# A change to a kernel

A Trainium2 kernel in raw Bass. Each change is traced through the code before it is run; then its result is given, and at the end why.

## The inputs

From the reference program:

~~~python
D_MODEL = 2048
BATCH = 1
SEQ = 256
DEPTH = 2
D_MIX = D_MODEL
ATTN_WIDTH = D_MIX // 2
ATTN_HEAD_DIM = 128
ATTN_HEADS = ATTN_WIDTH // ATTN_HEAD_DIM
ROPE_DIM = ATTN_HEAD_DIM // 4
ROPE_THETA = 500000.0
MOBA_BLOCK = 256
MOBA_TOPK = 3
Q_CHUNK = 16
SSD_WIDTH = D_MIX - ATTN_WIDTH
SSD_HEAD_DIM = 64
SSD_HEADS = SSD_WIDTH // SSD_HEAD_DIM
SSD_GROUPS = 2
SSD_STATE = 128
SSD_CONV = 4
SSD_CHUNK = 128
CONV_DIM = SSD_WIDTH + 2 * SSD_GROUPS * SSD_STATE
IN_DIM = 3 * ATTN_WIDTH + SSD_WIDTH + CONV_DIM + SSD_HEADS
D_FF = 4 * D_MODEL
NORM_EPS = 1e-6
kernel_name = "hymba_moba_ssd_sandwich_trunk"
_drawn_inputs = setup_inputs
def setup_inputs(seed: int = 0) -> dict:
    key = jax.random.key(seed)
    ks = jax.random.split(key, 18)
    f32 = jnp.float32
    def normal(k, shape, scale):
        return jax.random.normal(k, shape, f32) * scale
    def gain(k, shape):
        return 1.0 + 0.05 * jax.random.normal(k, shape, f32)
    x = jax.random.normal(ks[0], (BATCH, SEQ, D_MODEL), f32)
    offset = jax.random.randint(ks[1], (BATCH, 1), 0, 4096, dtype=jnp.int32)
    positions = offset + jnp.arange(SEQ, dtype=jnp.int32)[None, :]
    dt_init = jnp.exp(jax.random.uniform(ks[9], (DEPTH, SSD_HEADS), f32,
                                         math.log(1e-3), math.log(1e-1)))
    dt_bias = dt_init + jnp.log(-jnp.expm1(-dt_init))
    a_log = jnp.log(jax.random.uniform(ks[10], (DEPTH, SSD_HEADS), f32, 1.0, 16.0))
    return {
        "x": x,
        "positions": positions,
        "pre_mix_norm": gain(ks[2], (DEPTH, D_MODEL)),
        "post_mix_norm": gain(ks[3], (DEPTH, D_MODEL)),
        "pre_mlp_norm": gain(ks[4], (DEPTH, D_MODEL)),
        "post_mlp_norm": gain(ks[5], (DEPTH, D_MODEL)),
        "w_in": normal(ks[6], (DEPTH, D_MODEL, IN_DIM), D_MODEL ** -0.5),
        "conv_w": normal(ks[7], (DEPTH, SSD_CONV, CONV_DIM), SSD_CONV ** -0.5),
        "conv_b": normal(ks[8], (DEPTH, CONV_DIM), 0.01),
        "dt_bias": dt_bias,
        "a_log": a_log,
        "d_skip": gain(ks[11], (DEPTH, SSD_HEADS)),
        "attn_out_norm": gain(ks[12], (DEPTH, ATTN_WIDTH)),
        "ssd_out_norm": gain(ks[13], (DEPTH, SSD_WIDTH)),
        "w_out": normal(ks[14], (DEPTH, D_MIX, D_MODEL), D_MIX ** -0.5),
        "w_up": normal(ks[15], (DEPTH, D_MODEL, D_FF), D_MODEL ** -0.5),
        "w_down": normal(ks[16], (DEPTH, D_FF, D_MODEL), D_FF ** -0.5),
    }
def setup_inputs(seed=0):
    import zlib
    import numpy as np
    out = dict(_drawn_inputs(seed))
    spreads = {}
    factors = {'conv_b': 6.096}
    for name, (base, spread) in spreads.items():
        noise = np.random.default_rng([zlib.crc32(name.encode()), seed]).standard_normal(out[name].shape)
        drawn = base * np.exp(spread * noise) if base else spread * noise
        out[name] = __import__('jax').numpy.asarray(drawn.astype(out[name].dtype))
    for name, factor in factors.items():
        out[name] = (out[name] * factor).astype(out[name].dtype)
    return out
~~~

## The kernel

This version passes the check below. Parts that the changes do not touch are left out, as marked.

~~~python
# ... lines 1 to 4 stand in the diff
ALU = mybir.AluOpType
ACT = mybir.ActivationFunctionType
AX = mybir.AxisListType
F32 = mybir.dt.float32
F32R = mybir.dt.float32r
I32 = mybir.dt.int32
BF16 = mybir.dt.bfloat16
P = 128
DEPTH, D, SEQ, DFF = 2, 2048, 256, 8192
TT = SEQ // P
KT = D // P
HEADS, DH, ROPE, THETA = 8, 128, 32, 500000.0
HALF = ROPE // 2
AW = HEADS * DH
SH, SP_, SG, SN, TAPS = 16, 64, 2, 128, 4
SW = SH * SP_
# ... lines 21 to 23 left out
RING = 4
CK = 2
CB = 512
NC = KT // CK
W = CK * CB
WARM = 12
AHEAD = 3
B_XBC, B_Q, B_K, B_V, B_Z, B_OUT, B_MLP = 0, 3, 5, 7, 9, 11, 15
QUARTERS = 4
QB = DFF // QUARTERS // CB
NB = B_MLP + QUARTERS * 2 * QB
MIX_SLOTS = B_MLP * NC
COL_Q, COL_K, COL_V, COL_Z, COL_XBC = 0, AW, 2 * AW, 3 * AW, 3 * AW + SW
COL_DT = COL_XBC + CONV
NCT = CONV // P
G_MIX, G_MLP, G_ATTN, G_SSD = 0, KT, 2 * KT, 2 * KT + AW // P
G_TAP = G_SSD + SW // P
G_BIAS = G_TAP + TAPS * NCT
# ... lines 42 to 69 left out
NORM_BEFORE = {AHEAD: (0, 1), AHEAD + 1: (2, 3)}
NORM_BEHIND = {AHEAD + 2: (4,), AHEAD + 3: (5,), AHEAD + 4: (6,), AHEAD + 5: (7,)}
def is_first(q, i):
    return type(q) is int and type(i) is int and q == 0 and i == 0
def leaves(b):
    return NC * (b + 1) + AHEAD - 1
def trunk(nc, x, positions, pre_mix_norm, post_mix_norm, pre_mlp_norm, post_mlp_norm, w_in, conv_w,
          conv_b, dt_bias, a_log, d_skip, attn_out_norm, ssd_out_norm, w_out, w_up, w_down, out):
    ctx = ExitStack()
    with ctx:
        def sb(name, shape, dt=F32):
            return ctx.enter_context(nc.sbuf_tensor(name, shape, dt))
        raw = sb("raw", [P, RING, W])
        w_hi = sb("w_hi", [P, RING, W], F32R)
        w_lo = sb("w_lo", [P, RING, W], F32R)
        x_sb = sb("x_sb", [P, TT, D])
        a_both = sb("a_both", [P, KT, 2, SEQ], F32R)
        u_hi = sb("u_hi", [P, KT, SEQ], F32R)
        u_lo = sb("u_lo", [P, KT, SEQ], F32R)
        ybuf = sb("ybuf", [P, TT * D])
        xbcT = sb("xbcT", [P, NCT, SEQ])
# ... lines 91 to 94 left out
        convr = sb("convr", [P, 2, 2, TAPS - 1 + SEQ])
        wk = sb("wk", [P, 4, CB])
        cbm = sb("cbm", [P, TT * SG, P])
        wdt_both = sb("wdt_both", [P, 2 * KT * SH + P - 2 * SH], F32R)
# ... lines 99 to 104 left out
        cosT = sb("cosT", [ROPE, SEQ])
        sinT = sb("sinT", [ROPE, SEQ])
        inv_row = sb("inv_row", [P, SEQ])
# ... lines 108 to 124 left out
        wide = [ctx.enter_context(nc.psum_tensor(f"wide{i}", [P, 4, CB], F32)) for i in range(2)]
        acc = [[wide[0][:, 2 * i + j] for j in range(2)] for i in range(2)]
        M = [wide[1][:, i] for i in range(4)]
        down_acc = [acc[1], [M[2], M[3]]]
        a_hi, a_lo = a_both[:, :, 0], a_both[:, :, 1]
        qk = ybuf[:, :].rearrange("p (h s) -> p h s", s=SEQ)
# ... lines 131 to 134 left out
        rope_t = convr[0:ROPE, 0, :, TAPS - 1:]
        wdt = wk[:, 3, 0:KT * SH].rearrange("p (k n) -> p k n", n=SH)
        dtT = wk[:, 0, 0:SEQ]
        wdt_parts = wdt_both[:, 0:2 * KT * SH].rearrange("p (k a n) -> p k a n", a=2, n=SH)
# ... lines 139 to 141 left out
        tab_pos, tab_angle, tab_turn, tab_sin = (tab[:, i * SEQ:(i + 1) * SEQ] for i in range(1, 5))
# ... lines 143 to 149 left out
        diag = wk[:, 1, 0:SEQ].rearrange("p (t n) -> p t n", t=TT)
        junk = cbm[:, :, :].rearrange("p a n -> p (a n)")
        up_banks = 2 * QB * QUARTERS
        per = dict(
            hi_ready=NB * NC,
            split_done=NB * NC,
            mm_done=NB * NC,
            x_ready=16,
            xT_mm=16, xT_hi=16, xT_ready=16,
            x_ms=1, x_inv=1,
# ... lines 160 to 165 stand in the diff
            sega_hi=8, sega_ready=8, seg_mm=8, sege_ready=8, segm_ready=8, yd_mm=8, yoff_mm=2,
            y_added=4, yoff_mul=2, yoff_added=2,
            rope_swapped=8, rope_mul=8, rope_cos=8, rope_ready=8,
            score_mm=4, nmax_ready=4, probs_ready=4, pt_mm=4, pt_a=4, pt_v=4, pv_mm=4, attn_out=4,
            attn_ms=1, attn_inv=1, attn_ready=1, attnT_mm=4, attnT_hi=4, attnT_ready=4,
# ... lines 171 to 181 left out
        sem = {n: ctx.enter_context(nc.semaphore(n)) for n in per}
        raw_landed = [ctx.enter_context(nc.semaphore(f"raw_landed{s}")) for s in range(RING)]
        acc_free = [ctx.enter_context(nc.semaphore(f"acc_free{i}")) for i in range(2)]
        names = ["const_step", "const_ready", "ident_ready", "prm_landed", "out_norms_landed", "row_landed", "row_ready", "pos_landed",
                 "table_step", "table_angle", "table_sin", "table_ready", "prm_mm", "prm_copied",
                 "out_landed"]
        x_landed = [ctx.enter_context(nc.semaphore(f"x_landed{c}")) for c in range(4)]
        once = {n: ctx.enter_context(nc.semaphore(n)) for n in names}
        def upto(name, l, n):
# ... lines 191 to 204 stand in the diff
            n = SH // SG
            return a[:, g * n:(g + 1) * n].unsqueeze(2).broadcast_to([P, n, SP_])
        def four(a):
            return a.rearrange("p (h n) -> p h n", h=4)
        block = ctx.enter_context(nc.Block())
# ... lines 210 to 214 left out
            engine.dma_start(probs[r0:r0 + n, 0:DEPTH * P].rearrange("r (l n) -> r l n", n=P),
                             a.rearrange("l (r n) -> r l n", n=P)).then_inc(once[landed], 16)
        @block.sync
        def _(sp):
            def load(b, c, src):
# ... lines 220 to 234 stand in the diff
                    with sp.Fori(0, QB) as i:
                        load_block(l * NB + q * (2 * QB) + i + B_MLP, w_up, l, 0, q * (QB * CB) + i * CB)
                    with sp.Fori(0, QB) as i:
                        load_block(l * NB + q * (2 * QB) + i + (B_MLP + QB), w_down, l, q * (QB * CB), i * CB)
            for c in range(AHEAD):
                load(DEPTH * NB, c, w_in[0, c * CK * P:(c + 1) * CK * P, COL_XBC:COL_XBC + CB])
            for c in range(4):
                for t in range(TT):
                    sp.wait_ge(*upto("x_ready", DEPTH, 2 * c + t + 1))
                    sp.dma_start(out[0, t * P:(t + 1) * P, c * CB:(c + 1) * CB],
                                 x_sb[:, t, c * CB:(c + 1) * CB]).then_inc(once["out_landed"], 16)
            for s in range(RING):
                sp.wait_ge(raw_landed[s], 16 * (2 * DEPTH * NB + (1 if s < AHEAD else 0)))
            sp.wait_ge(once["out_landed"], 16 * 4 * TT)
        @block.gpsimd
        def _(pool):
            step, ready = once["const_step"], once["const_ready"]
            pool.memset(ident[:], 0.0).then_inc(step, 1)
            pool.memset(sq[:], 0.0).then_inc(sem["mm_done"], RING)
            pool.memset(ysq[:], 0.0).then_inc(acc_free[0], 2)
            pool.memset(minus_half[:], -0.5).then_inc(acc_free[1], 2)
# ... lines 256 to 272 left out
            pool.memset(convr[:, :, :, 0:TAPS - 1], 0.0).then_inc(ready, 1)
# ... lines 274 to 292 left out
            pool.tensor_copy(wdt_both[:, 2 * KT * SH:], wdt_w).then_inc(ready, 1)
# ... lines 294 to 296 left out
            pool.tensor_scalar(cosT[:], tab_turn, -2.0, 1.0, ALU.mult, ALU.add).then_inc(once["table_ready"], 1)
# ... lines 298 to 301 left out
            with pool.Fori(0, DEPTH) as l:
# ... lines 303 to 305 left out
                pool.wait_ge(sem["mm_done"], RING + chunk(l * NB, 0))
                pool.dma_start(wdt, w_in[bass.ds(l, 1), :, COL_DT:COL_DT + SH]
# ... lines 308 to 339 left out
                pool.wait_ge(*upto("xT_ready", l, 16))
                pool.tensor_copy(row[:].rearrange("p i n -> p (i n)"),
                                 row_all[:].rearrange("p l i n -> p (l i n)")[:, bass.ds(l * (3 * SH) + 3 * SH, 3 * SH)])
                pool.tensor_copy(prm[:], prm_next[:].rearrange("p l n -> p (l n)")[:, bass.ds(l * NPRM, NPRM)])\
# ... lines 344 to 346 left out
        def _(act):
            act.dma_start(tab_pos.bitcast(I32), positions[0].partition_broadcast(ROPE))\
                .then_inc(once["pos_landed"], 16)
            load_parameters(act, "prm_landed", G_MIX, KT, pre_mix_norm)
            load_parameters(act, "prm_landed", G_MLP, KT, pre_mlp_norm)
            load_x(act, 0)
            act.wait_ge(sem["split_done"], RING)
            act.activation(tab_first, mx[0:ROPE, :], ACT.Sin).then_inc(once["table_sin"], 1)
            def round_hi(b, c):
                act.wait_ge(raw_landed[c % RING], (b * (NC // RING) + c // RING + 1) * 16)
                act.wait_ge(sem["mm_done"], chunk(b, c) + 1)
                act.activation(w_hi[:, c % RING], raw[:, c % RING], ACT.Copy).then_inc(sem["hi_ready"], 1)
            round_hi(0, 0)
            act.wait_ge(once["prm_mm"], DEPTH)
            act.activation(prm[:], M[2][:, 0:NPRM], ACT.Copy).then_inc(sem["prm_ready"], 1)
# ... lines 362 to 367 left out
            with act.Fori(0, DEPTH) as l:
# ... lines 369 to 374 left out
                def load_gain(gains):
                    act.dma_start(zg[:], gains[bass.ds(l, 1)].rearrange("a n -> (a n)").partition_broadcast(P))\
                        .then_inc(sem["gain_landed"], 16)
                def x_hi(n, j, gain):
                    act.wait_ge(*upto("xT_mm", l, 8 * n + j + 1))
                    for kk in range(2):
                        k = 2 * j + kk
                        ins = act.activation(a_hi[:, k], M[j % 4][:, kk * SEQ:(kk + 1) * SEQ], ACT.Copy,
# ... lines 383 to 388 left out
                def norm_turn(n, slot, gain, split):
# ... lines 390 to 394 left out
                    if AHEAD <= slot < AHEAD + 4:
                        x_squares(n, slot - AHEAD)
                def to_hi(name, n, j, bank, gain):
                    act.wait_ge(*upto(name + "_mm", l, n))
                    for kk in range(2):
                        k = 2 * j + kk
                        ins = act.activation(u_hi[:, k], M[bank][:, kk * SEQ:(kk + 1) * SEQ], ACT.Copy,
                                             scale=prm[:, gain + k:gain + k + 1])
                    ins.then_inc(sem[name + "_hi"], 1)
                act.wait_ge(*upto("prm_ready", l, 1))
# ... lines 405 to 410 stand in the diff
                    if slot == leaves(0):
                        act.wait_ge(*upto("diag_mm", l, 1))
                        act.activation(inv_row[:], M[0][:, 0:SEQ], ACT.Copy).then_inc(sem["inv_row_ready"], 1)
                    if slot == AD_DT:
                        act.wait_ge(*upto("dt_abs", l, 1))
# ... lines 416 to 422 left out
                    for i in range(3):
                        if slot == leaves(i) + 3:
                            act.wait_ge(*upto("conv_step", l, 16 * (i + 1)))
                            act.activation(xbcT[:, 4 * i:4 * i + 4], xbcT[:, 4 * i:4 * i + 4], ACT.Silu)\
                                .then_inc(sem["silu_ready"], 1)
                    for i in range(TT * SG):
                        if slot == AD_XTOK + i:
                            t, g = divmod(i, SG)
                            act.wait_ge(*upto("xtok_mm", l, i + 1))
                            act.activation(x_tok[:, t, g * CB:(g + 1) * CB], M[i][:], ACT.Copy)\
                                .then_inc(sem["xtok_ready"], 1)
                    if slot == AD_CB:
                        act.wait_ge(*upto("btok_mm", l, 1))
                        act.activation(b_tok[:].rearrange("p g n -> p (g n)"), M[0][:, 0:SG * SN], ACT.Copy)\
                            .then_inc(sem["btok_ready"], 1)
                    if slot == AD_STATE:
                        act.wait_ge(*upto("state_mm", l, 1))
                        act.activation(wk[:, 2], M[0][:], ACT.Copy)
                        act.activation(wk[:, 3], M[3][:], ACT.Copy).then_inc(sem["state_ready"], 1)
# ... lines 442 to 447 left out
                    for p in range(4):
# ... lines 449 to 459 left out
                        if slot == AD_PT[p]:
                            act.wait_ge(*upto("pt_mm", l, p + 1))
                            act.activation(probsT[:, 0:3 * P], M[1][:, 0:3 * P], ACT.Copy).then_inc(sem["pt_a"], 1)
                    for i in range(2):
                        if slot == leaves(B_V + i):
                            act.wait_ge(*through(l, B_V + i))
                            for t in range(TT):
                                act.activation(v_tok[:, t, i * CB:(i + 1) * CB], acc[(B_V + i) % 2][t][:], ACT.Copy,
                                               scale=st[:, X_INV, t:t + 1]).then_inc(acc_free[(B_V + i) % 2], 1)
                    for g in range(SG):
                        if slot == leaves(B_Z + g):
                            act.wait_ge(*through(l, B_Z + g))
                            for t in range(TT):
                                act.activation(zs[:, t, g * CB:(g + 1) * CB], acc[(B_Z + g) % 2][t][:], ACT.Silu,
                                               scale=st[:, X_INV, t:t + 1]).then_inc(acc_free[(B_Z + g) % 2], 1)
                        if slot == leaves(B_Z + g) + 1:
# ... lines 476 to 492 left out
                    for i in range(4):
                        if slot == leaves(B_OUT + i):
                            for t in range(TT):
                                first = (i, t) == (3, 0)
                                act.wait_ge(*(upto("tile_done", l, 1) if first else through(l, B_OUT + i)))
                                a = acc[(B_OUT + i) % 2][t]
                                square(a[:], ysq[:, t, i:i + 1])
                def up_pair(q, i):
                    for j in range(2):
# ... lines 502 to 509 left out
                        if first:
                            assert squares[0] == SQ_X1
                            act.wait_ge(*left(l, B_MLP - 1, 2))
                            load_gain(post_mlp_norm)
                        act.wait_ge(sem["mm_done"], RING + chunk(b + 1, 0))
# ... lines 515 to 518 left out
                        for k in range(2):
                            n = q * (2 * QB) + i * 4 + (2 * j + k)
                            act.wait_ge(*upto("u_sq", l, n + 3))
                            u = u_hi[:, 8 * i + 4 * j + 2 * k:8 * i + 4 * j + 2 * k + 2] if type(i) is int else \
                                u_hi[:, bass.ds(i * 8 + (4 * j + 2 * k), 2)]
                            act.activation(u.rearrange("p k s -> p (k s)"), wk[:, 2 + k], ACT.Copy)\
                                .then_inc(sem["u_hi_ready"], 1)
                def down_pair(q, i):
                    for j in range(2):
                        b = l * NB + q * (2 * QB) + i * 2 + (B_MLP + QB + j)
                        for c in range(AHEAD, NC):
                            round_hi(b, c)
                        for c in range(AHEAD):
# ... lines 532 to 540 left out
                with act.Fori(0, QUARTERS - 1) as q:
                    with act.Fori(0, QB // 2) as i:
                        down_pair(q, i)
                    with act.Fori(0, QB // 2) as i:
# ... lines 545 to 549 left out
        def _(pe):
# ... lines 551 to 556 left out
            def take(b, c):
                pe.wait_ge(sem["split_done"], RING + 1 + chunk(b, c))
            def token_chunk(c, banks, s_hi, s_lo, tile_first=False):
                for i in range(CK * TT):
                    kk, t = (i % CK, i // CK) if tile_first else (i // TT, i % TT)
                    k = c * CK + kk
                    wh, wl = (w[:, c % RING, kk * CB:(kk + 1) * CB] for w in (w_hi, w_lo))
                    o = banks[t]
# ... lines 565 to 567 left out
                    ins = pe.matmul(o, sl, wh, start=False, stop=(k == KT - 1))
                    if tile_first and i == CK - 1:
                        ins.then_inc(sem["tile_done"], 1)
                ins.then_inc(sem["mm_done"], 1)
            def feature_chunk(c, par, lo_ready=None):
                def o(m):
                    return acc[par][m // 2][:, m % 2 * SEQ:(m % 2 + 1) * SEQ]
                def w(a, kk, m):
                    return a[:, c % RING, kk * CB + m * P:kk * CB + (m + 1) * P]
                if lo_ready:
                    for kk in range(CK):
                        k = c * CK + kk
                        for m in range(CB // P):
                            pe.matmul(o(m), w(w_hi, kk, m), a_hi[:, k], start=(k == 0 and m % 2 == 0), stop=False,
                                      skip_group_check=True)
                            pe.matmul(o(m), w(w_lo, kk, m), a_hi[:, k], start=False, stop=False,
                                      skip_group_check=True)
                    pe.wait_ge(*lo_ready)
                    for kk in range(CK):
                        for m in range(CB // P):
                            ins = pe.matmul(o(m), w(w_hi, kk, m), a_lo[:, c * CK + kk], start=False, stop=False,
                                            skip_group_check=True)
                    ins.then_inc(sem["mm_done"], 1)
                    return
                for kk in range(CK):
                    k = c * CK + kk
                    for m in range(CB // P):
                        pe.matmul(o(m), w(w_hi, kk, m), a_hi[:, k], start=(k == 0 and m % 2 == 0), stop=False,
                                  skip_group_check=True)
# ... lines 597 to 602 stand in the diff
                    return a[:, c % RING, kk * CB + m * P:kk * CB + (m + 1) * P]
                if lo_ready:
                    take(b, c)
                    for kk in range(CK):
                        k = c * CK + kk
                        for m in range(CB // P):
                            pe.matmul(wide[j][:, m, 0:SEQ], w(w_hi, kk, m), a_hi[:, k], start=(k == 0), stop=False,
                                      skip_group_check=True)
                            pe.matmul(wide[j][:, m, 0:SEQ], w(w_lo, kk, m), a_hi[:, k], start=False, stop=False,
                                      skip_group_check=True)
                    pe.wait_ge(*lo_ready)
                    for kk in range(CK):
                        for m in range(CB // P):
                            ins = pe.matmul(wide[j][:, m, SEQ:2 * SEQ], w(w_hi, kk, m), a_lo[:, c * CK + kk],
                                            start=False, stop=False, skip_group_check=True)
                    ins.then_inc(sem["mm_done"], 1)
                    return
                pe.wait_ge(sem["hi_ready"], chunk(b, c) + 1)
                for kk in range(CK):
                    k = c * CK + kk
                    for m in range(CB // P):
                        pe.matmul(wide[j][:, m], w(w_hi, kk, m), a_both[:, k].rearrange("p a s -> p (a s)"),
                                  start=(k == 0), stop=False, skip_group_check=True)
                take(b, c)
                for kk in range(CK):
                    k = c * CK + kk
                    for m in range(CB // P):
                        ins = pe.matmul(wide[j][:, m, 0:SEQ], w(w_lo, kk, m), a_hi[:, k], start=False,
                                        stop=(k == KT - 1), skip_group_check=True)
                ins.then_inc(sem["mm_done"], 1)
            with pe.Fori(0, DEPTH) as l:
                def x_turn(n, j):
                    if j % 2 == 0:
                        pe.wait_ge(*upto("x_ready", l, 8 * n + j + 2))
                    if j >= 4:
                        pe.wait_ge(*upto("xT_ready", l, 8 * n + j - 3))
                    for kk in range(2):
                        for t in range(TT):
                            k = 2 * j + kk
                            ins = pe.transpose(M[j % 4][:, kk * SEQ + t * P:kk * SEQ + (t + 1) * P],
                                               x_sb[:, t, k * P:(k + 1) * P], ident[:])
                    ins.then_inc(sem["xT_mm"], 1)
                def inv_row_and_dt():
# ... lines 646 to 651 left out
                    o = M[1][:, 0:SEQ]
                    for k in range(KT):
                        w = wdt_both[:, k * 2 * SH:k * 2 * SH + P]
                        pe.matmul(o, w, a_hi[:, k], start=(k == 0), stop=False)
                        ins = pe.matmul(o, w, a_lo[:, k], start=False, stop=(k == KT - 1))
# ... lines 657 to 662 left out
                def decays():
                    pe.wait_ge(*upto("adt_ready", l, 1))
                    pe.wait_ge(*upto("inv_row_ready", l, 1))
# ... lines 666 to 668 left out
                def x_tokens(i):
                    t, g = divmod(i, SG)
# ... lines 671 to 721 left out
                def scores(p):
# ... lines 723 to 727 left out
                    for hh in range(2):
                        h = 2 * p + hh
                        o = M[0][:, hh * SEQ:(hh + 1) * SEQ]
                        pe.matmul(o, qk[:, h, P:SEQ], qk[:, HEADS + h], start=(hh == 0), stop=False,
                                  skip_group_check=True)
                        pe.matmul(o[:, P:SEQ], ident_b[:], cmask[:], start=False, stop=True,
                                  skip_group_check=True)
                    for hh in range(2):
                        h = 2 * p + hh
                        o = M[3][:, hh * P:(hh + 1) * P]
                        pe.matmul(o, qk[:, h, 0:P], qk[:, HEADS + h, 0:P], start=(hh == 0), stop=False,
                                  skip_group_check=True)
                        ins = pe.matmul(o, ident_b[:], cmask[:], start=False, stop=True, skip_group_check=True)
# ... lines 741 to 752 left out
                def values(p):
                    pe.wait_ge(*upto("pt_a", l, p + 1))
                    pe.wait_ge(*upto("pt_v", l, p + 1))
                    pe.wait_ge(*left(l, B_V + p // 2, 2))
# ... lines 757 to 766 left out
                def attn_turn(j):
# ... lines 768 to 771 left out
                    for kk in range(2):
                        for t in range(TT):
                            ins = pe.transpose(M[ATTNT_BANK[j]][:, kk * SEQ + t * P:kk * SEQ + (t + 1) * P],
                                               attn[:, 2 * j + kk, t, :], ident[:])
                    ins.then_inc(sem["attnT_mm"], 1)
                def ssd_turn(j):
# ... lines 778 to 782 left out
                    for kk in range(2):
                        for t in range(TT):
                            k = 2 * j + kk
                            ins = pe.transpose(M[SSDT_BANK[j]][:, kk * SEQ + t * P:kk * SEQ + (t + 1) * P],
                                               ys[:, t, k * P:(k + 1) * P], ident[:])
                    ins.then_inc(sem["ssdT_mm"], 1)
                def stay_warm():
                    for _ in range(WARM):
                        pe.matmul(M[0][:, 0:P], ident[:], ident[:], start=True, stop=True)
                stay_warm()
                x_turn(0, 0)
# ... lines 794 to 811 stand in the diff
                        token_chunk(c, acc[b % 2], u_hi, u_lo, slot == MIX_SLOTS - 1)
                    for j in NORM_PE.get(slot, ()):
                        x_turn(0, j)
                    if slot == PE_DT:
                        inv_row_and_dt()
# ... lines 817 to 842 left out
                def up_pair(q, i):
                    for j in range(2):
# ... lines 845 to 849 left out
                        if first:
                            pe.wait_ge(*left(l, B_OUT + 2, 2))
                            pe.wait_ge(*left(l, B_OUT + 3, 2))
                        pe.wait_ge(*up_left(l, j, q * (QB // 2) + i, 0))
                        pe.wait_ge(*down_left(l, j, q * (QB // 2), 0))
                        for c in range(NC):
                            b = l * NB + q * (2 * QB) + i * 2 + (B_MLP + j)
                            hi_first = first and c == 0
                            pe.wait_ge(*upto("xT_hi" if hi_first else "xT_ready", l, 8 + c + 1))
                            wide_chunk(c, j, b, upto("xT_ready", l, 8 + 1) if hi_first else None)
# ... lines 860 to 862 left out
                def down_pair(q, i):
                    for j in range(2):
                        pe.wait_ge(*up_left(l, j, (q + 1) * (QB // 2), 0))
                        pe.wait_ge(*down_left(l, j, q * (QB // 2) + i, 0))
                        for c in range(NC):
                            take(l * NB + q * (2 * QB) + i * 2 + (B_MLP + QB + j), c)
                            pe.wait_ge(*upto("u_ready", l, q * (2 * QB) + (c + 1)))
                            last = type(q) is int and (i, j, c) == (QB // 2 - 1, 1, NC - 1)
# ... lines 871 to 873 left out
                with pe.Fori(0, QUARTERS - 1) as q:
                    with pe.Fori(0, QB // 2) as i:
                        down_pair(q, i)
                    with pe.Fori(0, QB // 2) as i:
# ... lines 878 to 881 left out
        def _(dve):
            dve.memset(mx[:], 0.0).then_inc(sem["split_done"], RING)
# ... lines 884 to 889 left out
            def split_lo(b, c):
                dve.wait_ge(sem["hi_ready"], chunk(b, c) + 1)
                dve.tensor_tensor(w_lo[:, c % RING], raw[:, c % RING], w_hi[:, c % RING].bitcast(F32),
                                  ALU.subtract).then_inc(sem["split_done"], 1)
# ... lines 894 to 919 left out
            with dve.Fori(0, DEPTH) as l:
# ... lines 921 to 925 left out
                def x_lo(n, j, gain):
                    dve.wait_ge(*upto("xT_hi", l, 8 * n + j + 1))
                    for kk in range(2):
                        k = 2 * j + kk
                        ins = dve.scalar_tensor_tensor(a_lo[:, k], M[j % 4][:, kk * SEQ:(kk + 1) * SEQ],
                                                       prm[:, gain + k:gain + k + 1], a_hi[:, k].bitcast(F32),
                                                       ALU.mult, ALU.subtract)
                    ins.then_inc(sem["xT_ready"], 1)
                def x_mean(squares):
                    dve.wait_ge(*upto("squared", l, squares))
                    link(dve.tensor_reduce(st[:, X_SUM], sq[:], AX.X, ALU.add))
                    dve.tensor_scalar(st[:, X_MS], st[:, X_SUM], 1.0 / D, EPS, ALU.mult, ALU.add)\
                        .then_inc(sem["x_ms"], 1)
                def to_lo(name, n, j, bank, gain):
                    dve.wait_ge(*upto(name + "_hi", l, n))
                    for kk in range(2):
                        k = 2 * j + kk
                        ins = dve.scalar_tensor_tensor(u_lo[:, k], M[bank][:, kk * SEQ:(kk + 1) * SEQ],
# ... lines 944 to 946 left out
                def y_mean(squares):
                    dve.wait_ge(*upto("squared", l, squares))
                    link(dve.tensor_reduce(st[:, Y_SUM], ysq[:], AX.X, ALU.add))
                    if squares == SQ_Y0:
                        ins = dve.tensor_scalar(st[:, Y_MS], st[:, Y_SUM], 1.0 / D, EPS, ALU.mult, ALU.add)
                    else:
                        ins = dve.scalar_tensor_tensor(st[:, Y_MS], st[:, Y_SUM], 1.0 / D, st[:, X_EPS],
                                                       ALU.mult, ALU.add)
                    ins.then_inc(sem["y_ms"], 1)
                def update_x(n, c):
# ... lines 957 to 959 left out
                    for t in range(TT):
                        dve.wait_ge(*(upto("y_gained", l, 2 * c + t + 1) if n else left(l, B_OUT + c, t + 1)))
                        dve.scalar_tensor_tensor(x_sb[:, t, cols], y[:, t, cols], st[:, Y_INV, t:t + 1],
                                                 x_sb[:, t, cols], ALU.mult, ALU.add).then_inc(sem["x_ready"], 1)
                def norm_turn(n, slot, gain, split):
                    for j in NORM_BEFORE.get(slot, ()):
                        if n and slot == AHEAD:
# ... lines 967 to 969 left out
                    if n and slot in (AHEAD, AHEAD + 1):
                        update_x(0, slot - AHEAD + 2)
                    for j in NORM_BEHIND.get(slot, ()):
                        x_lo(n, j, gain)
                def dt_steps():
                    dve.wait_ge(*upto("dt_turned", l, 1))
                    dve.wait_ge(*upto("x_inv", l, 1))
                    for t in range(TT):
                        for part in range(2):
                            src = M[1][:, t * P + part * SH:t * P + (part + 1) * SH]
                            link(dve.scalar_tensor_tensor(dts[:, DT_IN, t], src, st[:, X_INV, t:t + 1],
                                                          dts[:, DT_IN, t] if part else row[:, 0],
                                                          ALU.mult, ALU.add))
# ... lines 983 to 985 left out
                    link(dve.tensor_scalar(dts[:, DT_TMP], dts[:, DT_EXP], 2.0, None, ALU.add))
# ... lines 987 to 990 left out
                    for k in (15, 13, 11, 9, 7, 5, 3):
                        link(dve.scalar_tensor_tensor(dts[:, DT], dts[:, DT], 1.0 / k, dts[:, DT_S2],
                                                      ALU.add, ALU.mult))
                    link(dve.scalar_tensor_tensor(dts[:, DT], dts[:, DT], 1.0, dts[:, DT_S], ALU.add, ALU.mult))
                    link(dve.tensor_scalar(dts[:, DT_TMP], dts[:, DT_IN], 0.0, None, ALU.max))
                    link(dve.scalar_tensor_tensor(dts[:, DT], dts[:, DT], 2.0, dts[:, DT_TMP], ALU.mult, ALU.add))
                    dve.wait_ge(*upto("row_exp", l, 1))
                    link(dve.scalar_tensor_tensor(dts[:, A_DT], dts[:, DT], -1.0,
                                                  row[:, 1].unsqueeze(1).broadcast_to([P, TT, SH]),
                                                  ALU.mult, ALU.mult))
                    dve.tensor_copy(adt_hi[:], dts[:, A_DT]).then_inc(sem["adt_hi_ready"], 1)
                    dve.wait_ge(*upto("adt_hi_ready", l, 1))
                    dve.tensor_tensor(adt_lo[:], dts[:, A_DT], adt_hi[:].bitcast(F32), ALU.subtract)\
# ... lines 1004 to 1010 stand in the diff
                            n = n0 + 2 * (TAPS - 1 - tap) + m
                            src = convr[:, k, m, tap:tap + SEQ]
                            wt = prm[:, G_TAP + tap * NCT + ct:G_TAP + tap * NCT + ct + 1]
                            if tap == TAPS - 1:
                                ins = dve.tensor_scalar(xbcT[:, ct], src, wt, prm[:, G_BIAS + ct:G_BIAS + ct + 1],
                                                        ALU.mult, ALU.add)
                            else:
                                dve.wait_ge(*upto("conv_step", l, n - 1))
                                ins = dve.scalar_tensor_tensor(xbcT[:, ct], src, wt, xbcT[:, ct],
                                                               ALU.mult, ALU.add)
                            ins.then_inc(sem["conv_step"], 1)
                def two(a):
                    return a.rearrange("p (m s) -> p m s", m=2)
                inv_two = inv_row[:].unsqueeze(1).broadcast_to([P, 2, SEQ])
                dve.wait_ge(*upto("prm_ready", l, 1))
                for slot in range(AHEAD, MIX_SLOTS + AHEAD):
# ... lines 1027 to 1033 stand in the diff
                    if slot == AHEAD + 4:
                        x_mean(SQ_X0)
                    if slot == AD_DIAG:
                        dve.wait_ge(*upto("x_inv", l, 1))
                        for t in range(TT):
                            ins = dve.tensor_scalar(diag[:, t], ident[:], st[:, X_INV, t:t + 1], None, ALU.mult)
                        ins.then_inc(sem["diag_ready"], 1)
# ... lines 1041 to 1055 stand in the diff
                        dve.wait_ge(*upto("dt_mm", l, 1))
                        dve.tensor_copy(dtT, M[1][:, 0:SEQ]).then_inc(sem["dtT_ready"], 1)
                    if slot == AD_DT:
                        dt_steps()
                    if slot == AD_XDT:
                        for i in range(TT * SG):
                            t, g = divmod(i, SG)
# ... lines 1063 to 1082 left out
                    for j in range(4):
                        if slot == AD_Y[j]:
                            t, g = divmod(j, SG)
                            dve.wait_ge(*upto("yd_mm", l, 2 * j + 2))
                            ysg = ys[:, t, g * CB:(g + 1) * CB]
                            dve.tensor_tensor(ysg, ysg, M[3 * g][:], ALU.add).then_inc(sem["y_added"], 1)
                            if t:
# ... lines 1090 to 1095 left out
                                dve.tensor_tensor(ysg, ysg, wk[:, 2 + g], ALU.add).then_inc(sem["yoff_added"], 1)
                    for r in range(8):
                        if slot == AD_ROPE[r]:
                            dve.stream_shuffle(rope_t, qk[0:ROPE, 2 * r:2 * r + 2],
# ... lines 1100 to 1102 left out
                            dve.tensor_tensor(rope_t, rope_t,
                                              sinT[:].unsqueeze(1).broadcast_to([ROPE, 2, SEQ]), ALU.mult)\
                                .then_inc(sem["rope_mul"], 1)
                        if slot == AD_ROPE[r] + 1:
                            dve.wait_ge(*upto("rope_mul", l, r + 1))
                            dve.wait_ge(*upto("rope_cos", l, r + 1))
                            rot = qk[0:ROPE, 2 * r:2 * r + 2]
                            dve.tensor_tensor(rot, rot, rope_t, ALU.add).then_inc(sem["rope_ready"], 1)
                    for p in range(4):
                        if slot == AD_SOFT[p]:
                            dve.wait_ge(*upto("score_mm", l, p + 1))
                            mxv = mx[:].rearrange("p (h t) -> p h t", t=TT)
                            link(dve.tensor_reduce(mxv[:, :, 1], two(M[0][:]), AX.X, ALU.max))
                            link(dve.tensor_reduce(mxv[:, :, 0], two(M[3][:, 0:2 * P]), AX.X, ALU.max))
# ... lines 1117 to 1127 left out
                    if slot == AD_ATTN_NORM:
                        dve.wait_ge(*upto("squared", l, SQ_A))
                        dve.tensor_scalar(st[:, A_MS], ssq[:, 0], 1.0 / AW, EPS, ALU.mult, ALU.add)\
# ... lines 1131 to 1137 left out
                    for g in range(SG):
                        ms, inv = (S0_MS, S0_INV) if g == 0 else (S1_MS, S1_INV)
                        if slot == leaves(B_Z + g):
                            dve.wait_ge(*left(l, B_Z + g, 2))
# ... lines 1142 to 1156 left out
                    for i in range(4):
                        if slot == leaves(B_OUT + i):
                            if i == 0:
                                dve.wait_ge(*upto("gain_landed", l, 16))
                            for t in range(TT):
# ... lines 1162 to 1165 left out
                                dve.tensor_tensor(y[:, t, cols], acc[(B_OUT + i) % 2][t][:], zg[:, cols], ALU.mult)\
                                    .then_inc(acc_free[(B_OUT + i) % 2], 1)
# ... lines 1168 to 1212 left out
                def down_pair(q, i):
                    for j in range(2):
# ... lines 1215 to 1223 left out
                        for t in range(TT):
# ... lines 1225 to 1228 left out
                            else:
                                dve.wait_ge(sem["mm_done"], RING + chunk(b + 1, 0))
                            dve.tensor_tensor(yp, yp, down_acc[j][t], ALU.add).then_inc(sem[f"down_left{j}"], 1)
# ... lines 1232 to 1268 left out
~~~

## The check

Each version is built for the chip and then run in the instruction-level simulator with its race detector on. The run must end, and the outputs must be finite and agree with the reference within bounds. A version can fail by a data race, a semaphore race, a deadlock, NaN or inf, wrong values, a read of memory that it has not written, or a refusal by the build. The simulator fills memory that was never written with NaN and refuses most reads of bytes that still belong to an earlier tile.

## Change 1, to the kernel above

~~~diff
--- before.py
+++ after.py
@@ -1,4 +1,5 @@
 from contextlib import ExitStack
+import itertools
 import numpy as np
 import concourse.bass as bass
 from concourse import mybir
@@ -160,6 +161,7 @@
             diag_ready=1, diag_mm=1, inv_row_ready=1,
             prm_ready=1, wdt_landed=16, wdt_hi_ready=1, wdt_ready=1,
             dt_mm=1, dtT_ready=1, dt_turned=1, dt_abs=1, dt_exp=1, row_exp=1, adt_hi_ready=1, adt_ready=1, decay_mm=1, decay_ready=1,
+            right_half=12, half_scaled=12,
             conv_step=48, silu_ready=3,
             xtok_mm=4, xtok_ready=4, skip_done=4, xdt_ready=4, xdd_ready=2,
             btok_mm=1, btok_ready=1, cb_mm=1, cbm_ready=1, state_mm=1, state_ready=1,
@@ -191,14 +193,29 @@
             return sem[name], l * per[name] + n
         def chunk(b, c):
             return b * NC + c
+        def half_through(l, b, k):
+            return sem["mm_done"], RING + chunk(l * NB + b, 0) + NC // 2 * (k + 1)
+        def half_left(l, b, k):
+            return acc_free[1 - k], l * per_acc[1 - k] + 2 + 2 * b + (2 if k else 0)
+        def half(b, k):
+            return 2 * (b - 1) + k + 1
+        def half_slot(b, k):
+            return NC * b + NC // 2 * (k + 1) + AHEAD - 1
         def through(l, b):
             return sem["mm_done"], RING + chunk(l * NB + b + 1, 0)
+        per_acc = [2 * (1 + (B_V - 1) + (B_MLP - B_V) // 2), 2 * ((B_V - 1) + (B_MLP - B_V) // 2)]
         def left(l, b, n):
-            return acc_free[b % 2], 2 * (l * ((B_MLP + 1 - b % 2) // 2) + b // 2) + 2 + n
+            before = 0 if b == 0 else 2 * (B_V - 1 + (b - B_V) // 2) + (0 if b % 2 else 2)
+            return acc_free[b % 2], l * per_acc[b % 2] + before + 2 + n
         def up_left(l, j, pairs, n):
             return sem[f"up_left{j}"], l * per["up_left0"] + 2 * pairs + 2 + n
         def down_left(l, j, pairs, n):
             return sem[f"down_left{j}"], l * per["down_left0"] + 2 * pairs + 2 + n
+        def half_home(b, k):
+            r = (b - B_Q) * 2 + k
+            return convr[:, k, :, TAPS - 1:] if b < B_Q else qk[:, 2 * r:2 * r + 2]
+        def pair(i):
+            return wide[0][:, 2 * i:2 * i + 2]
         def heads8(a, t, g):
             return a[:, t, g * CB:(g + 1) * CB].rearrange("p (h n) -> p h n", h=SH // SG)
         def per_head(a, g):
@@ -220,15 +237,26 @@
                 sp.wait_ge(sem["split_done"], chunk(b, c) + 1)
                 sp.dma_start(raw[:, c % RING].rearrange("p (k n) -> p k n", k=CK),
                              src.rearrange("(k p) n -> p k n", p=P)).then_inc(raw_landed[c % RING], 16)
+            def load_halves(b, w, l, c0):
+                for c in range(NC):
+                    k, c4 = divmod(c, NC // 2)
+                    sp.wait_ge(sem["split_done"], chunk(b, c) + 1)
+                    sp.dma_start(raw[:, c % RING].rearrange("p (k n) -> p k n", k=2 * CK),
+                                 w[l, c4 * 2 * CK * P:(c4 + 1) * 2 * CK * P, bass.ds(c0 + k * SEQ, SEQ)]
+                                 .rearrange("(k p) n -> p k n", p=P)).then_inc(raw_landed[c % RING], 16)
             def load_block(b, w, l, r0, c0):
                 for c in range(NC):
                     load(b, c, w[l, bass.ds(r0 + c * CK * P, CK * P), bass.ds(c0, CB)])
             load_parameters(sp, "prm_landed", G_TAP, TAPS * NCT, conv_w.rearrange("l k n -> l (k n)"))
             load_parameters(sp, "prm_landed", G_BIAS, NCT, conv_b)
             with sp.Fori(0, DEPTH) as l:
-                for b0, n, c0 in ((B_XBC, B_Q - B_XBC, COL_XBC), (B_Q, B_OUT - B_Q, COL_Q)):
-                    with sp.Fori(0, n) as i:
-                        load_block(l * NB + b0 + i, w_in, l, 0, i * CB + c0)
+                load_block(l * NB + B_XBC, w_in, l, 0, COL_XBC)
+                with sp.Fori(0, B_Q - B_XBC - 1) as i:
+                    load_halves(l * NB + (B_XBC + 1) + i, w_in, l, i * CB + (COL_XBC + CB))
+                with sp.Fori(0, B_V - B_Q) as i:
+                    load_halves(l * NB + B_Q + i, w_in, l, i * CB + COL_Q)
+                with sp.Fori(0, B_OUT - B_V) as i:
+                    load_block(l * NB + B_V + i, w_in, l, 0, i * CB + COL_V)
                 with sp.Fori(0, B_MLP - B_OUT) as i:
                     load_block(l * NB + B_OUT + i, w_out, l, 0, i * CB)
                 with sp.Fori(0, QUARTERS) as q:
@@ -405,6 +433,13 @@
                 for slot in range(AHEAD, MIX_SLOTS + AHEAD):
                     b, c = divmod(slot, NC)
                     norm_turn(0, slot, G_MIX, lambda: round_hi(l * NB + b, c))
+                    for i, k in itertools.product(range(1, B_V), range(2)):
+                        if slot == half_slot(i, k):
+                            act.wait_ge(*half_through(l, i, k))
+                            if i in (B_XBC + 1, B_XBC + 2):
+                                act.wait_ge(*upto("conv_step", l, 16 * (i - 1) + 8 * (k + 1)))
+                            act.activation(half_home(i, k), pair(1 - k)[:, :, SEQ:2 * SEQ], ACT.Copy)\
+                                .then_inc(sem["right_half"], 1)
                     if slot == AD_DIAG:
                         act.wait_ge(*upto("wdt_landed", l, 16))
                         act.activation(wdt_hi, wdt, ACT.Copy).then_inc(sem["wdt_hi_ready"], 1)
@@ -597,6 +632,24 @@
                         pe.matmul(o(m), w(w_hi, kk, m), a_lo[:, k], start=False, stop=False, skip_group_check=True)
                         ins = pe.matmul(o(m), w(w_lo, kk, m), a_hi[:, k], start=False, stop=(k == KT - 1),
                                         skip_group_check=True)
+                ins.then_inc(sem["mm_done"], 1)
+            def half_chunk(c, b):
+                k, c4 = divmod(c, NC // 2)
+                banks = acc[1 - k]
+                def w(a, kk, m):
+                    return a[:, c % RING, kk * SEQ + m * P:kk * SEQ + (m + 1) * P]
+                pe.wait_ge(sem["hi_ready"], chunk(b, c) + 1)
+                for kk in range(2 * CK):
+                    kt = c4 * 2 * CK + kk
+                    for m in range(2):
+                        pe.matmul(banks[m], w(w_hi, kk, m), a_both[:, kt].rearrange("p a s -> p (a s)"),
+                                  start=(kt == 0), stop=False, skip_group_check=True)
+                take(b, c)
+                for kk in range(2 * CK):
+                    kt = c4 * 2 * CK + kk
+                    for m in range(2):
+                        ins = pe.matmul(banks[m][:, 0:SEQ], w(w_lo, kk, m), a_hi[:, kt], start=False,
+                                        stop=(kt == KT - 1), skip_group_check=True)
                 ins.then_inc(sem["mm_done"], 1)
             def wide_chunk(c, j, b, lo_ready=None):
                 def w(a, kk, m):
@@ -794,18 +847,26 @@
                 x_turn(0, 1)
                 for slot in range(MIX_SLOTS):
                     b, c = divmod(slot, NC)
-                    if c == 0:
+                    if 0 < b < B_V:
+                        if c == 0:
+                            pe.wait_ge(*(half_left(l, b - 1, 0) if b > 1 else (acc_free[1], l * per_acc[1] + 2)))
+                        if c == NC // 2:
+                            pe.wait_ge(*(half_left(l, b - 1, 1) if b > 1 else left(l, 0, 2)))
+                    elif c == 0:
                         pe.wait_ge(*left(l, b, 0))
                     if slot == 0:
                         pe.wait_ge(*down_left(l, 0, 0, 0))
                         pe.wait_ge(*down_left(l, 1, 0, 0))
-                    take(l * NB + b, c)
+                    if b == 0 or b >= B_V:
+                        take(l * NB + b, c)
                     if b == 0:
                         pe.wait_ge(*upto("xT_ready" if c else "xT_hi", l, c + 1))
                     if b == B_OUT:
                         pe.wait_ge(*(upto("attnT_ready", l, c + 1) if c < 4 else upto("ssdT_ready", l, c - 3)))
-                    if b < B_V:
-                        feature_chunk(c, b % 2, upto("xT_ready", l, 1) if slot == 0 else None)
+                    if b == 0:
+                        feature_chunk(c, 0, upto("xT_ready", l, 1) if slot == 0 else None)
+                    elif b < B_V:
+                        half_chunk(c, l * NB + b)
                     elif b < B_OUT:
                         token_chunk(c, acc[b % 2], a_hi, a_lo)
                     else:
@@ -1004,7 +1065,7 @@
                         .then_inc(sem["adt_ready"], 1)
                 def conv(b, k):
                     n0 = 16 * b + 8 * k
-                    dve.wait_ge(*left(l, b, k + 1))
+                    dve.wait_ge(*(upto("half_scaled", l, half(b, k)) if b else left(l, 0, k + 1)))
                     for tap in range(TAPS - 1, -1, -1):
                         for m in range(2):
                             ct = 4 * b + 2 * k + m
@@ -1027,7 +1088,7 @@
                     b, c = divmod(slot, NC)
                     if slot in AD_ROPE:
                         r = AD_ROPE.index(slot)
-                        dve.wait_ge(*left(l, B_Q + r // 2, r % 2 + 1))
+                        dve.wait_ge(*upto("half_scaled", l, half(B_Q + r // 2, r % 2)))
                         if r:
                             dve.wait_ge(*upto("rope_ready", l, r))
                     norm_turn(0, slot, G_MIX, lambda: split_lo(l * NB + b, c))
@@ -1041,15 +1102,19 @@
                         dve.wait_ge(*upto("wdt_hi_ready", l, 1))
                         dve.tensor_tensor(wdt_lo, wdt, wdt_hi.bitcast(F32), ALU.subtract)\
                             .then_inc(sem["wdt_ready"], 1)
-                    for i in range(B_V):
-                        if slot == leaves(i):
-                            dve.wait_ge(*through(l, i))
-                            dve.wait_ge(*upto("inv_row_ready", l, 1))
-                            for k in range(2):
-                                r = (i - B_Q) * 2 + k
-                                dst = convr[:, k, :, TAPS - 1:] if i < B_Q else qk[:, 2 * r:2 * r + 2]
-                                dve.tensor_tensor(dst, two(acc[i % 2][k][:]), inv_two, ALU.mult)\
-                                    .then_inc(acc_free[i % 2], 1)
+                    if slot == leaves(0):
+                        dve.wait_ge(*through(l, 0))
+                        dve.wait_ge(*upto("inv_row_ready", l, 1))
+                        for k in range(2):
+                            dve.tensor_tensor(convr[:, k, :, TAPS - 1:], two(acc[0][k][:]), inv_two, ALU.mult)\
+                                .then_inc(acc_free[0], 1)
+                    for i, k in itertools.product(range(1, B_V), range(2)):
+                        if slot == half_slot(i, k):
+                            dst = half_home(i, k)
+                            dve.wait_ge(*upto("right_half", l, half(i, k)))
+                            dve.tensor_tensor(dst, pair(1 - k)[:, :, 0:SEQ], dst, ALU.add).then_inc(acc_free[1 - k], 2)
+                            dve.wait_ge(*half_left(l, i, k))
+                            dve.tensor_tensor(dst, dst, inv_two, ALU.mult).then_inc(sem["half_scaled"], 1)
                         if i < B_Q and slot in (leaves(i) + 1, leaves(i) + 2):
                             conv(i, slot - leaves(i) - 1)
                     if slot == AD_DTT:
~~~

### Trace

1. The diff, hunk by hunk.
 - Import: adds `itertools`.
 - `per`: adds semaphores `right_half=12` and `half_scaled=12`. `conv_step=48` stays.
 - Helpers: adds `half_through`, `half_left`, `half`, `half_slot`, `half_home`, `pair`, `per_acc`, and renumbers `left` over `acc_free`.
 - sync: blocks 1 to 6 are loaded by `load_halves` in four k-tiles of 256 columns into `raw`.
 - ACT: in slot `half_slot(i, k)`, copies the right halves of `pair(1 - k)` to `half_home` and increments `right_half`.
 - PE: adds `half_chunk` on `acc[1 - k]`, gates it with `hi_ready` then `take`, and changes the bank waits.
 - DVE: `conv` and the rope step wait on `half_scaled`. The eviction loop is split into a block-0 part and a product loop over `range(1, B_V)` and `range(2)`.

2. Slots and constants. KT = 16, CK = 2, so NC = 8, and AHEAD = 3. `leaves(b)` = 8(b+1)+2, so `leaves(0)` = 10, `leaves(1)` = 18, `leaves(2)` = 26. `half_slot(b, k)` = 8b+4(k+1)+2, so (1,0) is 14, (1,1) is 18, and (6,1) is 58. There are twelve halves (b = 1..6), which agrees with 12 for both new semaphores. `half(1,0)` = 1 and `half(6,1)` = 12.

3. Do the loads fill the operand that PE reads? For c = 0, `k, c4` = 0, 0, so rows 0 to 511 and columns c0..c0+255 go in as four tiles of 256, which is 1024 = W. For c = 4, k = 1 and c4 = 0, giving columns c0+256 on. For c = 7, c4 = 3 and the rows are 1536 to 2047. PE reads `kk * SEQ + m * P`, with kk up to 3 and m up to 1, ending at 1024. The layout agrees, and `sp.wait_ge(sem["split_done"], chunk(b, c) + 1)` keeps the ring rule.

4. Is `half_chunk` legal? Each moving operand is `a_both[:, kt]` viewed as 512 columns, and `banks[m]` is one 512-float bank. `start=(kt == 0)` comes once per bank, in the hi pass, and the lo pass then accumulates into columns 0 to 255. That fits the one-bank limit and the zero-region rule in the Trainium skill's PSUM page. For k = 0 the banks are `acc[1]`, wide0 banks 2 and 3; for k = 1 they are banks 0 and 1.

5. The `acc_free` counts. `per_acc` is computed with B_V = 7 and B_MLP = 15: per_acc[0] = 2(1+6+4) = 22 and per_acc[1] = 2(6+4) = 20. Parity 0 gets 2 from block 0, 12 from the k = 1 halves and 8 from blocks 8, 10, 12 and 14: 22. Parity 1 gets 12 from the k = 0 halves and 8 from 7, 9, 11 and 13: 20. `left(l, 7, 0)` has before = 12 and `left(l, 8, 0)` has before = 2(6+0)+2 = 14. Both match. In the first trip PE's block-1 wait is `acc_free[1]` at 2, met by Pool's `minus_half` memset.

6. The DVE product loop. The new body is an `if slot == half_slot(i, k):` and, at the same indentation, the unchanged lines `if i < B_Q and slot in (leaves(i) + 1, leaves(i) + 2):` with `conv(i, slot - leaves(i) - 1)`. Before, these lay under `for i in range(B_V)`. Now i starts at 1 and each i comes twice. Which `conv` calls are made?
 - i = 0: none. Slots 11 and 12 were its slots; the new `if slot == leaves(0):` block holds only the two evictions and no `conv`.
 - i = 1: slots 19 and 20, each twice, for k = 0 and 1.
 - i = 2: slots 27 and 28, each twice.
 The span of old lines 1041 to 1055 is wholly in the diff, so no call for block 0 hides there; the passing version already made it in this loop.

7. Who needs block 0's `conv_step`? On ACT, in program order, the first two:
 - Slot 13 = `leaves(0) + 3`: `act.wait_ge(*upto("conv_step", l, 16 * (i + 1)))` with i = 0 and l = 0 needs 16.
 - Slot 14: the new `upto("conv_step", l, 16 * (i - 1) + 8 * (k + 1))` needs 8.
 The only printed increment of `conv_step` is in `conv`, and its first call is DVE's slot 19. At slot 13 the value is 0.

8. Can DVE reach slot 19 without ACT? At slot 14 DVE needs `dve.wait_ge(*upto("right_half", l, half(i, k)))`, that is, 1, from ACT's slot 14, behind ACT's blocked slot 13. Moreover `split_lo` for chunk 14 needs `hi_ready` at 15, and ACT has rounded only chunks 0 to 13. So DVE stops at slot 14. PE stops at chunk 14 on `hi_ready` as well, and sync stops once the ring is full. The cycle is ACT slot 13, DVE slot 19, DVE slot 14, ACT slot 14.

9. Even if DVE arrived at slot 19, `conv(1, 0)` has n0 = 16. Its first tap pair raises `conv_step` to 2, then tap 2, m = 0 gives n = 18 and waits for 17 on the same engine that would have to raise it. That is a second certain stop. The doubled calls, 8 × 8 = 64 a layer against 48, would matter only afterwards.

10. Does anything fail before slot 13? By then the new accesses, besides the loads of step 3, are the block-0 eviction (DVE, after `through(l, 0)` and `inv_row_ready`) and PE's chunks 8 to 13.
 - Chunks 8 to 11 write banks 2 and 3 of wide0, which no printed line reads then.
 - Chunk 12 writes banks 0 and 1 after `left(l, 0, 2)`: `acc_free[0]` at 4, which is 2 from Pool plus both evictions. That wait closes the bank question.
 - The hi pass runs before `take`, while DVE's `split_lo` reads `w_hi`; both only read it. ACT rewrites that slot only after `mm_done`.
 - `convr` is first rewritten at slot 14, after the stop.

11. Would the build refuse something? `pair(1 - k)[:, :, SEQ:2 * SEQ]` is [P, 2, 256] across two banks, matching `half_home`. The DVE add takes one PSUM input and one SBUF input, which the PSUM page allows. The output is fp32 in SBUF. No printed operand breaks a rule.

12. Weighing: the load layout, the bank counts and the PSUM groups hold. The missing `conv(0, ·)` leaves ACT waiting for 16 on a semaphore at 0 in the first layer, on every schedule, before any of the more delicate bank sharing begins. The forecast is a deadlock.

Verdict before the run: it deadlocks (chance of passing: 2 in 100).

### Result

The version deadlocked.

~~~text
DeadlockException: Deadlock detected!
simulate(): machine quiescent with 31 timeline(s) still parked — deadlock:
  core 0 I-10190: parked on SemWait { wait: SyncWait { sync_type: semaphore, id: 101, ant_name: Some("split_done"), wait_mode: sem_ge_reg, wait_value: None, wait_reg: Some("SP_tmp_160") }, receive_overhead_ns: 0 }
  core 0 I-1148: parked on SemWait { wait: SyncWait { sync_type: semaphore, id: 128, ant_name: Some("conv_step"), wait_mode: sem_ge_reg, wait_value: None, wait_reg: Some("Activation_tmp_1145") }, receive_overhead_ns: 8 }
  core 0 I-3609: parked on SemWait { wait: SyncWait { sync_type: semaphore, id: 100, ant_name: Some("hi_ready"), wait_mode: sem_ge_reg, wait_value: None, wait_reg: Some("PE_tmp_3529") }, receive_overhead_ns: 29 }
[cut]
~~~

## Trying a fix

Steps 6 to 9 found it. The Activation line parked on `conv_step` is slot 13's wait for 16; `hi_ready` and `split_done` park PE and SP behind it. The message is cut. A repair must call `conv` once per block and half, block 0 included.

~~~diff
--- before.py
+++ after.py
@@ -1116,5 +1116,6 @@
                             dve.wait_ge(*half_left(l, i, k))
                             dve.tensor_tensor(dst, dst, inv_two, ALU.mult).then_inc(sem["half_scaled"], 1)
-                        if i < B_Q and slot in (leaves(i) + 1, leaves(i) + 2):
+                    for i in range(B_Q):
+                        if slot in (leaves(i) + 1, leaves(i) + 2):
                             conv(i, slot - leaves(i) - 1)
                     if slot == AD_DTT:
~~~

The separate loop calls `conv` at slots 11, 12, 19, 20, 27 and 28, six times eight increments, so `conv_step` gains 48 a layer. ACT's 16 is met before slot 13, and its 24 for slot 22 comes from slot 19. Every `half_scaled` count precedes its `conv`. The remaining risk is what the deadlock hid: ACT now writes `qk` from slot 30, and left-out users of `ybuf` or `left` may not allow for that. A pass is likelier. Chance of passing: 80 in 100.

The patched version passed the check.

The run confirms, in the simulator (the patched version was not run on a chip), that `conv` once per block and half lets every wait be met. The patch cures the fault, adds no wait beyond those inside the restored `conv(0, ·)` calls and keeps the halved blocks whole. The forecast's risk over left-out users of `ybuf` and `left` was a guess at unprinted lines; the check found no failure there. No other printed place needs the same repair.

## Why change 1 failed

The rule comes from the code: a wait is met only by increments that are emitted. Before the change the two `conv` lines stood under `for i in range(B_V)`, which gave `i` the value 0 and each value once. A chip would hang too by the same counts (not run); the Trainium skill's page on debugging hangs names unsatisfiable semaphore waits as a cause.

The trace in hindsight. The forecast was right. Steps 6 and 7 decided it. Step 9's second stop and the doubled calls are absent from the patched version, where block 0's calls supply the first 16 and the six calls of eight increments make 48, equal to `conv_step=48`. The patched version's pass settles, for the simulator, the doubts of steps 3, 4, 5, 10 and 11 on load layout, PSUM groups, `acc_free` counts, bank hand-over and operands. Step 4's "Each moving operand" holds for the hi pass only: the lo pass moves `a_hi[:, kt]`, 256 columns, which leaves the step's conclusion as it is. Step 7 counts only the printed increments of `conv_step`, and step 8 takes the place of `round_hi` and `split_lo` in a slot from `norm_turn`, whose body is partly left out; the result agrees with both.

To carry over. When a loop's header is changed above lines that the diff leaves as context, list every call that those lines still make, with its index and how many times, and compare the increments with each wait, the first block's above all.
